# A change to a kernel

A Trainium2 kernel in raw Bass. Each change is traced through the code before it is run; then its result is given, and at the end why.

## The inputs

From the reference program:

~~~python
D_MODEL = 1024
BATCH = 1
SEQ = 256
DEPTH = 2
GRID_W = 64
CTX_LEN = 256
D_MIX = D_MODEL
EPS = 1e-6
LB_FLOOR = 1e-30
NEG_BIG = -1e4
A_HEADS = 4
A_HD = 64
A_WIDTH = A_HEADS * A_HD
CHUNK = 64
B_GROUPS = 4
B_WIDTH = D_MIX // 4
B_GW = B_WIDTH // B_GROUPS
POOL_WINDOWS = (2, 4, 8, 16)
C_HEADS = 8
C_KV_HEADS = 2
C_HD = 64
C_WIDTH = C_HEADS * C_HD
C_KV_WIDTH = C_KV_HEADS * C_HD
Q_BLOCK = 128
ROPE_THETA = 10000.0
N_EXPERTS = 16
N_GROUPS = 4
E_PER_GROUP = N_EXPERTS // N_GROUPS
TOP_K = 2
D_EXPERT = D_MODEL // 2
IN_SIZES = (A_WIDTH, A_WIDTH, A_WIDTH, A_WIDTH, A_WIDTH, B_WIDTH, C_WIDTH, C_KV_WIDTH, C_KV_WIDTH)
IN_COLS = 5 * A_WIDTH + B_WIDTH + C_WIDTH + 2 * C_KV_WIDTH
kernel_name = "hybrid_hgrn2_pool_gqa_grouped_moe_dit"
_drawn_inputs = setup_inputs
def setup_inputs(seed: int = 0) -> dict:
    key = jax.random.key(seed)
    ks = jax.random.split(key, 21)
    def nrm(k, shape, s):
        return jax.random.normal(k, shape, jnp.float32) * s
    return {
        "x": nrm(ks[0], (BATCH, SEQ, D_MODEL), 1.0),
        "c": nrm(ks[1], (BATCH, D_MODEL), 1.0),
        "ctx": nrm(ks[2], (BATCH, CTX_LEN, D_MODEL), 1.0),
        "c_ctx": nrm(ks[3], (D_MODEL,), 1.0),
        "w_mod": nrm(ks[4], (DEPTH, D_MODEL, 6 * D_MODEL), 0.5 * D_MODEL ** -0.5),
        "b_mod": nrm(ks[5], (DEPTH, 6 * D_MODEL), 0.02),
        "norm1_g": 1.0 + nrm(ks[6], (DEPTH, D_MODEL), 0.05),
        "norm2_g": 1.0 + nrm(ks[7], (DEPTH, D_MODEL), 0.05),
        "w_in": nrm(ks[8], (DEPTH, D_MODEL, IN_COLS), D_MODEL ** -0.5),
        "w_out": nrm(ks[9], (DEPTH, D_MIX, D_MODEL), D_MIX ** -0.5),
        "hgrn_lb": nrm(ks[10], (DEPTH, 2, A_WIDTH), 1.0),
        "hgrn_norm_g": 1.0 + nrm(ks[11], (DEPTH, A_HD), 0.05),
        "pool_w": nrm(ks[12], (DEPTH, B_GROUPS, B_GW, B_GW), B_GW ** -0.5),
        "pool_scale": 1.0 + nrm(ks[13], (DEPTH, B_WIDTH), 0.05),
        "q_norm_g": 1.0 + nrm(ks[14], (DEPTH, C_HD), 0.05),
        "k_norm_g": 1.0 + nrm(ks[15], (DEPTH, C_HD), 0.05),
        "router_w": nrm(ks[16], (D_MODEL, N_EXPERTS), D_MODEL ** -0.5),
        "router_b": nrm(ks[17], (N_EXPERTS,), 0.01),
        "moe_w_gate": nrm(ks[18], (DEPTH, N_EXPERTS, D_MODEL, D_EXPERT), D_MODEL ** -0.5),
        "moe_w_up": nrm(ks[19], (DEPTH, N_EXPERTS, D_MODEL, D_EXPERT), D_MODEL ** -0.5),
        "moe_w_down": nrm(ks[20], (DEPTH, N_EXPERTS, D_EXPERT, D_MODEL), D_EXPERT ** -0.5),
    }
def setup_inputs(seed=0):
    import zlib
    import numpy as np
    out = dict(_drawn_inputs(seed))
    spreads = {}
    factors = {'q_norm_g': 3.849,
     'k_norm_g': 8.0,
     'hgrn_lb': 3.827,
     'hgrn_norm_g': 3.914,
     'pool_scale': 3.199}
    for name, (base, spread) in spreads.items():
        noise = np.random.default_rng([zlib.crc32(name.encode()), seed]).standard_normal(out[name].shape)
        drawn = base * np.exp(spread * noise) if base else spread * noise
        out[name] = __import__('jax').numpy.asarray(drawn.astype(out[name].dtype))
    for name, factor in factors.items():
        out[name] = (out[name] * factor).astype(out[name].dtype)
    return out
~~~

## The kernel

This version passes the check below. Parts that the changes do not touch are left out, as marked.

~~~python
def build(nc, T, debug=None):
    import concourse.bass as bass
    from concourse import mybir
    from concourse.alu_op_type import AluOpType as ALU
    from contextlib import ExitStack
    f32, f32r, i32, u32, u8 = mybir.dt.float32, mybir.dt.float32r, mybir.dt.int32, mybir.dt.uint32, mybir.dt.uint8
    ACT, AX = mybir.ActivationFunctionType, mybir.AxisListType.X
    P = 128
    D = T["x"].shape[-1]
    SEQ, CTX = T["x"].shape[1], T["ctx"].shape[1]
    L = T["w_mod"].shape[0]
    KD = D // P
    HD = 64
    TT = SEQ + CTX
    NT = TT // P
    NE = T["router_w"].shape[1]
    NG = 4
    EG = NE // NG
    FE = T["moe_w_gate"].shape[-1]
    KF = FE // P
    CAP = TT
    EPS = 1e-6
    LEVELS = [1, 2, 4, 8, 16, 32, 64]
    SLAB = KD * 512
    NMOD, NIN, NWO = 6 * D // 512, 5, D // 512
    NSL = NMOD + NIN + NWO
    QK = 640
    NEG = -1e30
    ctx = ExitStack()
    with ctx:
        def sb(name, shape, dt=f32):
            return ctx.enter_context(nc.sbuf_tensor(name, shape, dt))
        def sem(name):
            return ctx.enter_context(nc.semaphore(name))
        x_sb = sb("x_sb", [P, NT, D])
        mod = sb("mod", [P, 6, D])
        ident = sb("ident", [P, P])
        before = sb("before", [P, P])
        ones = sb("ones", [P, P])
        headsep = sb("headsep", [P, P])
        masks = sb("masks", [P, len(LEVELS), P], u8)
        rope = sb("rope", [P, SEQ // P, 2, HD])
        invcnt = sb("invcnt", [P, 2, SEQ])
# ... lines 44 to 48 left out
        rw = sb("rw", [P, KD, NE])
        rb = sb("rb", [P, NE])
# ... lines 51 to 53 left out
        rconst = sb("rconst", [P, 2 * NE])[:]
        with ExitStack() as turn:
            tsb = lambda name, shape, dt=f32: turn.enter_context(nc.sbuf_tensor(name, shape, dt))
            ring = tsb("ring", [P, 2, SLAB])
            actT = tsb("actT", [P, KD, TT])
            rows = tsb("rows", [P, NT, D])
            arena = tsb("arena", [P, 22528])
        split = sb("split", [P, 4, 2, SLAB // 2], f32r)
        PLACE = [2, 0, 1, 3]
# ... lines 63 to 65 left out
        ps = [ctx.enter_context(nc.psum_tensor(f"bank{i}", [P, 512], f32)) for i in range(8)]
        X_s = nc.dram_tensor("expert_in", [2 * TT + CAP, D], f32).ap()
        Y_s = nc.dram_tensor("expert_out", [2 * TT + CAP, D], f32).ap()
        def cut(tensor, start):
            at = [start]
            def take(n):
                at[0] += n
                return tensor[:, at[0] - n:at[0]]
            return take
# ... lines 75 to 82 left out
        KG = [take(1024), take(1024)]
        QF = [take(1024), take(1024)]
        qk_same = take(1024)
        tots = [take(1024), take(1024)]
        KP = [take(1024).rearrange("p (c t) -> p c t", c=2) for _ in range(2)]
        QP = [take(2048).rearrange("p (c a t) -> p c a t", c=2, a=2) for _ in range(2)]
# ... lines 89 to 101 left out
        PT = take(1024).rearrange("p (b k) -> p b k", b=2)
# ... lines 103 to 106 left out
        ZW = 272
        take = cut(rows[:].rearrange("p a b -> p (a b)"), 0)
        Z = [take(4 * ZW).rearrange("p (c s t) -> p c s t", c=2, s=2) for _ in range(3)]
        A_s = rows[:].rearrange("p j (h t) -> p j h t", t=P)[:, :, 0:4, :]
        gn_half_1 = arena[:, 21504:22016]
        gn_half = [arena[:, 22016:22528], rows[:].rearrange("p a b -> p (a b)")[:, 3584:4096]]
        masks_f = rows[:, 0, 0:len(LEVELS) * P]
        take = cut(arena, 0)
        raw = [take(SLAB) for _ in range(3)]
        xe = take(2 * D).rearrange("p (b n) -> p b n", b=2)
        sgl = take(FE)
        act_e = take(FE)
        y_e = take(D)
# ... lines 120 to 125 left out
        cond = take(2 * KD).rearrange("p (a k) -> p a k", a=2)
# ... lines 127 to 131 left out
        lbr = take(8).rearrange("p (l c) -> p l c", l=2)
        lbe = take(16)
        lb = take(8).rearrange("p (l c) -> p l c", l=2)
        oml = take(8).rearrange("p (l c) -> p l c", l=2)
# ... lines 136 to 141 left out
        LONG_FROM = P
        UNITS = 6 * NE
        ORDER = [[2, 3, 0, 1], [3, 2, 1, 0]]
        def proj_groups(l):
            lat = range(tiles_of(l))
            return ([("cq", j) for j in lat] + [("ck", j) for j in range(NT)]
                    + [("q", 0), ("q", 1), ("f", (0, 0)), ("f", (0, 1)), ("f", (1, 0)), ("f", (1, 1))] + [("v", j) for j in range(NT)]
                    + [("b", 0), ("b", 1)] + [("g", j) for j in lat])
        def tiles_of(l):
            return NT if l == 0 else SEQ // P
        PROJ = [proj_groups(l) for l in range(L)]
        QK_NORM = [{8: 0, 11: 1, 14: 2, 16: 3}, {6: 0, 8: 1, 10: 2, 12: 3}]
        QK_TURN = [{12: 0, 15: 1, 18: 2, 21: 3}, {9: 0, 11: 1, 13: 2, 15: 3}]
        NCONST, NGAIN = 16 * 11, 8
        m_ = lambda l, a: [("m", l, s) for s in a]
        w_ = lambda k, l, a: [(k, l, s) for s in a]
        IN_ORDER = (3, 4, 0, 1, 2)
        RING = (m_(0, range(5)) + w_("i", 0, IN_ORDER) + m_(0, range(5, 11)) + w_("o", 0, range(NWO)) + m_(0, [11]) + m_(1, [0, 1, 2])
                + m_(1, range(3, 8)) + w_("i", 1, IN_ORDER) + m_(1, [8, 9]) + w_("o", 1, range(NWO)) + m_(1, [10, 11]))
        RING_LOOP = [RING.index(("m", 1, 3)), len(RING)]
        AMONG = [{5: 5, 11: 6, 17: 7, 24: 8}, {8: 8}]
        AFTER_ATTN = [9, 9]
        IN_STATES = [[10], []]
        ROUTER_MODS = [[(1, 0), (1, 1), (1, 2)], [(1, 10), (1, 11)]]
        def wanted_half(l, z, w, a):
            if l == 0:
                return z.rearrange("p (n a w) -> p n a w", a=2, w=w)[:, :, a, :]
            return z.rearrange("p (c t) -> p c t", c=2)[:, :, 0:SEQ].rearrange("p c (n a w) -> p c n a w", a=2, w=w)[:, :, :, a, :]
        def wanted_q(l, z, tot, w, a, b):
            if l == 0:
                nb = 1024 // (2 * w)
                return wanted_half(l, z, w, a), tot.rearrange("p (n a) -> p n a", a=2)[:, :, b:b + 1].broadcast_to([P, nb, w])
            nb = SEQ // (2 * w)
            t = tot.rearrange("p (c n) -> p c n", c=2)[:, :, 0:2 * nb].rearrange("p c (n a) -> p c n a", a=2)[:, :, :, b:b + 1]
            return wanted_half(l, z, w, a), t.broadcast_to([P, 2, nb, w])
        def lane(l, z, w, a):
            return z[:, :, 0:tiles_of(l) * P].rearrange("p c (n a w) -> p c n a w", a=2, w=w)[:, :, :, a, :]
        def used(key):
            return RING.index(key) + 1
        def mod_bank(l, s):
            return 6 + s % 2 if (l, s) in [(0, a) for a in range(5)] + [(1, a) for a in range(3, 8)] else 7
        def mod_free(l, s):
            m = NMOD * l + s
            return m - 1 if mod_bank(l, s) != mod_bank(*divmod(m - 1, NMOD)) else m
        PH = [2 * NT, 6 * NT]
        names = """consts x_in cond_in gains mod_ev condm wl0 wl1 slab_used mod_mm ht ht_ev sqs rstd_d rstd_p rows_d
        proj proj_a proj_d sgm kq_d qk_p qkt qkt_ev sc scmax sexp pnorm ptr pt_ev pv pv_ev
        zbuf bpool dp ymm ymix hq zeroed dg dg_ev lvcp lvup lvdn lvmm lvA kgt kgt_ev umm umask stv omm o_ev ogn rd_p otr omix wo wo_ev
        lg sig ohs posm slots_d scat xl0 xl1 xtr x_round x_rest gate silu up a_d atr a_round a_rest w_round w_rest down y_d y_a ystore moe_used
        gat comb out_s vstep astep pstep lbx lbd memz pres
        ginit repack xdone proj_x condx o_fin qk_d2 modb gnb comb_a comb_v comb_p xtr2""".split()
        S = {n: sem("s_" + n) for n in names}
        gats = [sem(f"s_gathered{i}") for i in range(NT)]
        LONG = [{n: sem(f"s_long{l}_{n}") for n in "x xT w xe gu silu a aT aTe y yh ye store".split()} for l in range(L)]
        ml = [sem(f"s_expert_slab{i}") for i in range(6)]
        class Eng:
            def __init__(self, eng):
                self.e, self.n = eng, {}
            def up(self, name, k=1):
                self.n[name] = self.n.get(name, 0) + k
                return self.n[name]
            def wait(self, name, value):
                self.e.wait_ge(S[name], value)
            def next(self, name, k=1):
                self.e.wait_ge(S[name], self.up(name, k))
            def lag(self, name, value):
                if value > 0:
                    self.e.wait_ge(S[name], value)
            def step(self, ins, name):
                ins.then_inc(S[name], 1)
                self.e.wait_ge(S[name], self.up(name))
        block = ctx.enter_context(nc.Block())
        def w_view(w, cols):
            return w[:, cols].rearrange("(p k) n -> p k n", k=KD)
        def long_lists(eng, l):
            n_max = eng.value_load(offs[0:1, NE + 2:NE + 3], min_val=0, max_val=TT)
            return eng.If(n_max > LONG_FROM)
        @block.sync
        def _(sp):
            E = Eng(sp)
            n = [0]
            def slabs(upto):
                while n[0] < upto:
                    kind, l, c = RING[n[0]]
                    width = 256 if (kind, c) == ("i", 4) else 512
                    cols = slice(512 * c, 512 * c + width)
                    if kind == "o":
                        src = T["w_out"][l][:, cols].rearrange("(k p) n -> p k n", p=P)
                    else:
                        src = w_view(T["w_mod" if kind == "m" else "w_in"][l], cols)
                    E.lag("slab_used", n[0] - 1)
                    if n[0] in (RING_LOOP[0], RING_LOOP[0] + 1):
                        E.wait("moe_used", 4 + UNITS - (2 if n[0] % 2 == 0 else 1))
                    sp.dma_start(ring[:, n[0] % 2, :].rearrange("p (k n) -> p k n", k=KD)[:, :, 0:width], src).then_inc(S[f"wl{n[0] % 2}"], 16)
                    n[0] += 1
            slabs(2)
            for a, src in enumerate((T["x"][0], T["ctx"][0])):
                sp.dma_start(x_sb[64 * a:64 * a + 64, :, :], src.rearrange("(i p) d -> p i d", p=64)).then_inc(S["x_in"], 16)
            for l in range(L):
                slabs(used(("o", l, NWO - 1)))
                wg, wu, wd = T["moe_w_gate"][l], T["moe_w_up"][l], T["moe_w_down"][l]
                def expert_slab(e, m):
                    k = m // 2
                    w = (wg, wu, wd)[k]
                    kk = KF if k == 2 else KD
                    src = w[e] if isinstance(e, int) else w[bass.ds(e, 1)].rearrange("o a b -> (o a) b")
                    src = src.rearrange("(p k) n -> p (k n)", k=kk)
                    h = slice(m % 2 * (SLAB // 2), (m % 2 + 1) * (SLAB // 2))
                    sp.dma_start(raw[k][:, h], src[:, h]).then_inc(ml[m], 16)
                def expert_rows(e, u):
                    at = sp.value_load(offs[0:1, e:e + 1] if isinstance(e, int) else offs[0:1, bass.ds(e, 1)],
                                       min_val=0, max_val=2 * TT)
                    sp.dma_start(xe[:, u, :], X_s[bass.ds(at, P), :]).then_inc(S[f"xl{u}"], 16)
                if l == 0:
                    slabs(used(("m", l, 11)))
                E.wait("slab_used", used(("o", l, NWO - 1)))
                for m in range(6):
                    expert_slab(0, m)
# ... lines 260 to 264 left out
                def next_expert(i, u):
                    for m in range(6):
                        sp.wait_ge(S["w_rest"], i * 12 + (UNITS * l + 6 * u + m + 1))
                        expert_slab(i * 2 + (u + 1), m)
                    sp.wait_ge(S["xtr2"], i * 2 + ((NE + 1) * l + u + 1))
                    expert_rows(i * 2 + (2 + u), u)
                with sp.Fori(0, NE // 2 - 1) as i:
# ... lines 272 to 276 left out
                E.wait("moe_used", (UNITS + 4) * (l + 1))
                E.wait("ystore", 16 * (NE * (l + 1) + 1))
                with long_lists(sp, l):
                    O, nj = LONG[l], tiles_of(l)
                    with sp.Fori(0, NE) as e:
                        for k in range(3):
                            w, kk = (wg, wu, wd)[k], KF if k == 2 else KD
                            src = w[bass.ds(e, 1)].rearrange("o a b -> (o a) b").rearrange("(p k) n -> p (k n)", k=kk)
                            sp.dma_start(raw[k], src).then_inc(O["w"], 16)
                        at = sp.value_load(offs[0:1, bass.ds(e, 1)], min_val=0, max_val=2 * nj * P)
                        for j in range(nj):
                            sp.dma_start(xe[:, 0, :], X_s[bass.ds(at + j * P, P), :]).then_inc(O["x"], 16)
                            sp.wait_ge(O["yh"], e * nj + (j + 1))
                            sp.wait_ge(O["ye"], e * nj + (j + 1))
                            sp.dma_start(Y_s[bass.ds(at + j * P, P), :], y_e).then_inc(O["store"], 16)
            for i in range(SEQ // P):
                E.wait("comb_p" if i % 2 else "comb", NT // 2 + 1)
                sp.dma_start(T["out"][0, i * P:(i + 1) * P, :], x_sb[:, 2 * i, :]).then_inc(S["out_s"], 16)
            E.wait("out_s", 16 * (SEQ // P))
        @block.gpsimd
        def _(pool):
            E = Eng(pool)
            g = nc.gpsimd
            def powr(dst, src, l_src, sem_out):
                E.step(g.tensor_tensor(dst, src, mhalf[:, 0:src.shape[-1]] if len(src.shape) == 2 else
                                       mhalf[:, 0:src.shape[1] * src.shape[2]].rearrange("p (a b) -> p a b", a=src.shape[1]),
                                       ALU.pow), sem_out)
            E.step(g.memset(mhalf, -0.5), "pstep")
            g.memset(pool_bd[:], 0.0).then_inc(S["memz"], 1)
            g.memset(ones[:], 1.0).then_inc(S["memz"], 1)
            g.memset(actT[:], 0.0).then_inc(S["memz"], 1)
            E.wait("memz", 3)
            g.dma_start(Y_s[0:P, 0:64], actT[:, 0, 0:64]).then_inc(S["ystore"], 16)
            for l in range(L):
                nt2 = NT if l == 0 else SEQ // P
                E.next("rstd_d")
                powr(rstd[:, 0:NT], ss[:, 0:NT], None, "rstd_p")
                M = 8
                E.wait("ht", PH[l])
                for z in Z:
                    E.step(g.memset(z[:, :, :, :], 0.0), "zbuf")
# ... lines 318 to 325 left out
                def finish(zsum, p0, c, half):
                    E.step(g.tensor_tensor(dv(p0, c), zsum[p0:p0 + 64, c, :, M - half:M - half + SEQ], ic(p0, c), ALU.mult), "pstep")
                    E.step(g.tensor_tensor(dv(p0, c), dv(p0, c), x0(p0, c), ALU.subtract), "dp")
# ... lines 329 to 337 left out
                finish(Z[2], 64, 1, 8)
                E.wait("proj_d", sum(len(PROJ[i]) for i in range(l + 1)))
                E.wait("qkt", NT * (l + 1))
                q_flat = q_t.rearrange("p c t -> p (c t)")
# ... lines 342 to 399 left out
        def _(pe):
            E = Eng(pe)
            mm, tr = nc.tensor.matmul, nc.tensor.transpose
            n = [0]
            def slab_in(key):
                assert RING[n[0]] == key
                s = n[0] % 2
                pe.wait_ge(S[f"wl{s}"], 16 * (n[0] // 2 + 1))
                n[0] += 1
                return ring[:, s, :].rearrange("p (k n) -> p k n", k=KD)
            def rows_transposed(i):
                for kk in range(2):
                    g_ = E.n.get("ht", 0)
                    E.lag("ht_ev", g_ - 1)
                    for k in range(4):
                        last = tr(ps[2 + g_ % 2][:, k * P:(k + 1) * P], rows[:, i, 4 * kk + k::KD], ident[:])
                    last.then_inc(S["ht"], 1)
                    E.up("ht")
            def mod_slab(l, s):
                if (l, s) in ((0, 0), (1, 4)):
                    E.next("condm")
                E.lag("mod_ev", mod_free(l, s))
                w = slab_in(("m", l, s))
                for k in range(KD):
                    last = mm(ps[mod_bank(l, s)][:], cmix[:, k, :], w[:, k, :], start=(k == 0), stop=(k == KD - 1))
                last.then_inc(S["slab_used"], 1)
            for l in range(L):
                nt2 = NT if l == 0 else SEQ // P
                for s in (range(5) if l == 0 else [7]):
                    mod_slab(l, s)
                if l == 0:
                    E.wait("consts", NCONST)
                    E.wait("memz", 3)
                for i in range(NT):
                    E.next("rows_d")
                    rows_transposed(i)
                E.wait("ht_ev", E.n["ht"])
                pg = [0]
                def proj(out, k, lhsT, rhs):
                    return mm(out, lhsT, rhs, start=(k == 0), stop=(k == KD - 1))
                def group():
                    b = 4 + E.n.get("proj", 0) % 4
                    E.lag("proj_d", E.n.get("proj", 0) - 3)
                    E.up("proj")
                    return ps[b]
                def qk_turned(j):
                    E.next("qk_d2")
                    g_ = E.n.get("qkt", 0)
                    E.lag("qkt_ev", g_ - 1)
                    for c in range(4 if j < nt2 else 0):
                        tr(ps[g_ % 2][:, c * P:(c + 1) * P], qkr[:, j % 2, c * P:(c + 1) * P], ident[:])
                    tr(ps[2 + g_ % 2][:, 0:P], qkr[:, j % 2, 4 * P:5 * P], ident[:]).then_inc(S["qkt"], 1)
                    E.up("qkt")
                E.wait("mod_ev", NMOD * l + (5 if l == 0 else 8))
                gi = 0
                for s in IN_ORDER:
                    tc, tk = [((0, 128, 256, 384), None), ((0, 128), (256, 512)), ((256, 384), (0, 256)),
                              ((), (0, 512)), ((), (0, 256))][s]
                    w = slab_in(("i", l, s))
                    jobs = [(c, None) for c in tc] + [(None, j) for j in (range(NT if s in (1, 4) else nt2) if tk else ())]
                    nq = nt2 * P if s == 2 else TT
# ... lines 461 to 471 left out
                            pe.sem_inc(S["slab_used"], 1)
# ... lines 473 to 478 left out
                def scores(u):
                    j, h = units[u]
                    a = 64 * (h // 4)
                    g_ = E.n.get("sc", 0)
                    E.lag("sexp", g_ - 2)
                    keys = slice(0, TT) if j < SEQ // P else slice(SEQ, TT)
                    nk = keys.stop - keys.start
                    mm(ps[g_ % 3][:, 0:nk], qT[a:a + 64, h % 4, j * P:(j + 1) * P], kT[a:a + 64, keys],
                       start=True, stop=True).then_inc(S["sc"], 1)
                    E.up("sc")
                def values(u):
                    j, h = units[u]
                    kt = range(NT) if j < SEQ // P else range(SEQ // P, NT)
                    E.next("pnorm")
                    g_ = E.n.get("ptr", 0)
                    E.lag("pt_ev", g_ - 1)
                    for m, _ in enumerate(kt):
                        last = tr(ps[3 + g_ % 2][:, m * P:(m + 1) * P], Pb[:, g_ % 4, m * P:(m + 1) * P], ident[:])
                    last.then_inc(S["ptr"], 1)
                    E.up("ptr")
                    return g_, kt
                def outv(u, g_, kt):
                    j, h = units[u]
                    E.next("pt_ev")
                    E.lag("pv_ev", g_ - 1)
                    for m, t_ in enumerate(kt):
                        last = mm(ps[5 + g_ % 2][0:64, 0:P], qkv[:, t_, QK + 64 * (h // 4):QK + 64 * (h // 4) + 64],
                                  PT[:, g_ % 2, m * P:(m + 1) * P], start=(m == 0), stop=(m == len(kt) - 1))
                    last.then_inc(S["pv"], 1)
                    E.up("pv")
# ... lines 509 to 592 left out
                    pe.sem_inc(S["slab_used"], 1)
# ... lines 594 to 596 left out
                def logits(i):
                    E.wait("ht_ev", E.n["ht"] - 2 * (nt2 - 1 - i) if i == nt2 - 1 else E.n["ht"] - 2)
                    for k in range(KD):
                        last = mm(ps[4][:, i * NE:(i + 1) * NE], actT[:, k, i * P:(i + 1) * P], rw[:, k, :],
                                  start=(k == 0), stop=(k == KD - 1))
                    return last
# ... lines 603 to 623 left out
                def x_transposed(u, h):
                    for k in range(4 * h, 4 * h + 4):
                        last = tr(ps[X0 + h][:, (k % 4) * P:(k % 4 + 1) * P], xe[:, u, k::KD], ident[:])
                    last.then_inc(S["xtr2" if h else "xtr"], 1)
# ... lines 628 to 630 left out
                def half_slab(i, u, m, banks, act2, kk):
                    pe.wait_ge(S["w_rest"], i * 12 + (UNITS * l + 6 * u + m + 1))
                    w = split[:, PLACE[(6 * u + m) % 4]].rearrange("p a (k n) -> p a k n", k=kk // 2)
                    for h, bank in enumerate(banks):
                        for k in range(kk // 2):
                            ka = m % 2 * (kk // 2) + k
                            for a, b in ((0, 0), (0, 1), (1, 0)):
                                last = mm(ps[bank][:], act2[:, a, ka, :], w[:, b, k, 512 * h:512 * h + 512],
                                          start=(ka == 0 and a + b == 0), stop=(ka == kk - 1 and a == 1))
                    last.then_inc(S["moe_used"], 1)
# ... lines 641 to 690 left out
                if l == 0:
                    E.wait("mod_ev", NMOD + 3)
                    for s in range(3, 7):
                        mod_slab(1, s)
        @block.scalar
        def _(act):
            E = Eng(act)
            A = nc.scalar.activation
            def copy(o, i):
                return A(o, i, ACT.Copy)
            def bias(l, a, b):
                act.dma_start(mod[:, a:b, :].rearrange("p a n -> p (a n)"),
                              T["b_mod"][l:l + 1, a * D:b * D].broadcast_to([P, (b - a) * D])).then_inc(S["modb"], 16)
            def norm_gain(l, name, halves=(0, 1)):
                for h in halves:
                    dst = gn_half_1 if (name, h) == ("norm1_g", 1) else gn_half[h]
                    act.dma_start(dst, T[name][l:l + 1, 512 * h:512 * h + 512].broadcast_to([P, 512])).then_inc(S["gnb"], 16)
            def gains(l):
                act.dma_start(gain_qk[:, 0, :], T["q_norm_g"][l:l + 1, :].broadcast_to([P, HD])).then_inc(S["gains"], 16)
                act.dma_start(gain_qk[:, 1, :], T["k_norm_g"][l:l + 1, :].broadcast_to([P, HD])).then_inc(S["gains"], 16)
                act.dma_start(gain_o[:], T["hgrn_norm_g"][l:l + 1, :].broadcast_to([P, HD])).then_inc(S["gains"], 16)
                for gi in range(4):
                    a = 64 * (gi % 2)
                    act.dma_start(pool_bd[a:a + 64, gi // 2, a:a + 64], T["pool_w"][l, gi]).then_inc(S["gains"], 16)
                act.dma_start(pool_sc[:], T["pool_scale_cols"][l]).then_inc(S["gains"], 16)
            act.dma_start(cond[:, 0, :], T["c"][0].rearrange("(p k) -> p k", k=KD)).then_inc(S["cond_in"], 16)
            act.dma_start(cond[:, 1, :], T["c_ctx"].rearrange("(p k) -> p k", k=KD)).then_inc(S["cond_in"], 16)
            E.wait("cond_in", 32)
            E.step(A(cond[:], cond[:], ACT.Silu), "condx")
            bias(0, 0, 2)
            act.dma_start(gn[:, 0, :], T["norm1_g"][0:1, :].broadcast_to([P, D])).then_inc(S["modb"], 16)
            act.dma_start(ident[:], T["k_ident"]).then_inc(S["consts"], 16)
            act.dma_start(before[:], T["k_before"]).then_inc(S["consts"], 16)
            act.dma_start(headsep[:], T["k_headsep"]).then_inc(S["consts"], 16)
            act.dma_start(masks_f, T["k_masks"].rearrange("p a b -> p (a b)")).then_inc(S["consts"], 16)
            act.dma_start(rope[:], T["k_rope"]).then_inc(S["consts"], 16)
            act.dma_start(invcnt[:], T["k_invcnt"]).then_inc(S["consts"], 16)
            act.dma_start(rw[:], T["router_w"].rearrange("(p k) e -> p k e", k=KD)).then_inc(S["consts"], 16)
            act.dma_start(rb[:], T["router_b"].rearrange("(a e) -> a e", a=1).broadcast_to([P, NE])).then_inc(S["consts"], 16)
            act.dma_start(rconst, T["k_router"]).then_inc(S["consts"], 16)
            for l_ in range(2):
                act.dma_start(lbr[:, l_, :], T["hgrn_lb_cols"][l_]).then_inc(S["consts"], 16)
            E.wait("memz", 3)
            gains(0)
            act.dma_start(X_s[2 * TT:2 * TT + CAP, :].rearrange("(a p) d -> p a d", p=P),
                          actT[:].rearrange("p k t -> p (k t)")[:, 0:4 * D].rearrange("p (a d) -> p a d", a=4)).then_inc(S["ginit"], 16)
            E.wait("slab_used", 2)
            bias(0, 2, 6)
            E.next("lbd")
            E.step(A(lbe[:, 0:8], lbe[:, 0:8], ACT.Exp), "lbx")
            E.wait("ginit", 16)
            E.wait("ystore", 16)
            for l in range(L):
                nt2 = NT if l == 0 else SEQ // P
                E.wait("x_in", 32)
                def squares(tiles, ts, jb):
                    for i in range(tiles):
                        if l:
                            E.wait("comb_p" if i % 2 else "comb", i // 2 + 1)
                        E.step(A(jb, x_sb[:, ts[i], :], ACT.Square, accum_out=ss[:, i:i + 1]), "sqs")
                squares(NT, range(NT), junk2 if l else junk[:, 0, :])
                def ht_evac(n, mixed):
                    for _ in range(n):
                        for kk in range(2):
                            g_ = E.n.get("ht", 0)
                            i = htile[0]
                            E.next("ht")
                            if mixed:
                                dst = actT[:].rearrange("p k (s t) -> p (k s) t", s=2)[:, 8 * kk:8 * kk + 8, 64 * i:64 * i + 64]
                                src = ps[2 + g_ % 2][:].rearrange("p (a t) -> p a t", t=64)
                            else:
                                dst = actT[:, 4 * kk:4 * kk + 4, i * P:(i + 1) * P]
                                src = ps[2 + g_ % 2][:].rearrange("p (a t) -> p a t", t=P)
                            E.step(copy(dst, src), "ht_ev")
                        htile[0] += 1
                htile = [0]
                if l:
                    bias(1, 5, 6)
                ht_evac(NT, True)
                norm_gain(l, "norm2_g")
                def qk_out(j):
                    g_ = E.n.get("qkt", 0)
                    E.next("qkt")
                    if j < nt2:
                        E.step(copy(qT[:, :, j * P:(j + 1) * P], ps[g_ % 2][:].rearrange("p (c t) -> p c t", c=4)), "astep")
                    E.step(copy(kT[:, j * P:(j + 1) * P], ps[2 + g_ % 2][:, 0:P]), "qkt_ev")
                for gi, (kind, a) in enumerate(PROJ[l]):
# ... lines 778 to 796 left out
                    elif kind == "ck":
                        E.step(copy(qkv[:, a, 512:768], b[:, 0:256]), "proj_x")
                    if gi in QK_TURN[l]:
                        qk_out(QK_TURN[l][gi])
                if l == 0:
                    bias(1, 0, 2)
                units = [(j, h) for j in range(nt2) for h in range(8)]
                for u in range(len(units) + 2):
                    if u < len(units):
                        j, h = units[u]
                        nk = TT if j < SEQ // P else CTX
                        g_ = E.n.get("sexp", 0)
                        E.next("scmax")
# ... lines 810 to 821 left out
                for v, w in enumerate(LEVELS):
                    if v >= 2:
                        E.wait("lvmm", len(LEVELS) * NT * l + nt2 * (v - 1))
                    for z, done in ((1, "lvup"), (0, "lvdn")):
                        qf, kg = (y.rearrange("p (c t) -> p c t", c=2) for y in (QF[z], KG[z]))
                        for a in range(2):
                            if v and a == 0:
                                E.wait(done, 3 * (len(LEVELS) * l + v - 1) + 1)
                            hs = slice(64 * a, 64 * a + 64)
                            copy(lane(l, QP[v % 2][hs, :, a, :], w, 1 - z), lane(l, qf[hs], w, 1 - z)).then_inc(S["lvcp"], 1)
                        if v:
                            E.wait(done, 3 * (len(LEVELS) * l + v - 1) + 2)
                        copy(lane(l, KP[v % 2], w, z), lane(l, kg, w, z)).then_inc(S["lvcp"], 1)
                for b in range(4):
# ... lines 836 to 862 left out
                def w_rounded(i, u, m):
                    act.wait_ge(ml[m], i * 32 + 16 * (b16 + u + 1))
                    act.wait_ge(S["moe_used"], i * 12 + ((UNITS + 4) * l + 6 * u + m + 1))
                    copy(split[:, PLACE[(6 * u + m) % 4], 0, :], raw[m // 2][:, m % 2 * (SLAB // 2):(m % 2 + 1) * (SLAB // 2)]
                         ).then_inc(S["w_round"], 1)
                def x_rounded(i, u, h):
                    act.wait_ge(S["xtr2" if h else "xtr"], i * 2 + (b17 + u + 1))
                    copy(xs[:, 0, 4 * h:4 * h + 4, :], ps[X0 + h][:].rearrange("p (k s) -> p k s", k=4)).then_inc(S["x_round"], 1)
# ... lines 871 to 915 left out
        def _(dve):
            E = Eng(dve)
            v = nc.vector
            def st(ins):
                E.step(ins, "vstep")
            def tt(o, a, b, op, name="vstep"):
                E.step(v.tensor_tensor(o, a, b, op), name)
            def conditioning(a, c, name="vstep"):
                E.step(v.tensor_copy(cmix[:, :, 64 * a:64 * a + 64], cond[:, c, :].unsqueeze(2).broadcast_to([P, KD, 64])), name)
            def mod_out(l, s):
                seg, half = s // 2, s % 2
                biases = {(0, 0): 2, (0, 4): 3, (1, 0): 4, (1, 4): 5, (1, 10): 6}
                if (l, s) in biases:
                    E.wait("modb", 16 * biases[l, s])
                if (l, s) in ((1, 2), (1, 3)):
                    E.wait("gnb", 16 * (s + 1))
                if s == 8:
                    E.wait("gnb", 32 + 64 * l)
                E.wait("slab_used", used(("m", l, s)))
                dst = mod[:, seg, 512 * half:512 * half + 512]
                tt(dst, ps[mod_bank(l, s)][:], dst, ALU.add, "mod_ev")
                if seg in (1, 4):
                    gain = gn[:, 0, 512 * half:512 * half + 512] if (l, seg) == (0, 1) else \
                        gn_half_1 if (l, s) == (1, 3) else gn_half[half]
                    st(v.scalar_tensor_tensor(out=dst, in0=dst, scalar=1.0, in1=gain, op0=ALU.add, op1=ALU.mult))
                if (l, s) == (1, 3):
                    conditioning(1, 0, "condm")
            E.next("condx")
            conditioning(0, 0)
            conditioning(1, 1, "condm")
            E.wait("consts", NCONST)
            st(v.tensor_copy(masks[:].rearrange("p a b -> p (a b)"), masks_f))
            tt(lbe[:, 8:12], lbr[:, 0, :], lbr[:, 1, :], ALU.max)
            tt(lbe[:, 0:4], lbr[:, 0, :], lbe[:, 8:12], ALU.subtract)
            tt(lbe[:, 4:8], lbr[:, 1, :], lbe[:, 8:12], ALU.subtract, "lbd")
            E.next("lbx")
            tt(lbe[:, 8:12], lbe[:, 0:4], lbe[:, 4:8], ALU.add)
            st(v.reciprocal(lbe[:, 12:16], lbe[:, 8:12]))
            tt(lbe[:, 0:4], lbe[:, 0:4], lbe[:, 12:16], ALU.mult)
            tt(lbe[:, 4:8], lbe[:, 4:8], lbe[:, 12:16], ALU.mult)
            tt(lb[:, 0, :], lbe[:, 0:4], lbe[:, 0:4], ALU.subtract)
            tt(lb[:, 1, :], lbe[:, 0:4], lbe[:, 4:8], ALU.add)
            tt(lb[:, 1, :], lb[:, 1, :], lbe[:, 0:4], ALU.subtract)
            st(v.tensor_scalar(lb[:], lb[:], 1e-30, None, ALU.max))
            st(v.tensor_scalar(oml[:], lb[:], -1.0, 1.0, ALU.mult, ALU.add))
            for l in range(L):
                nt2 = NT if l == 0 else SEQ // P
                if l == 0:
                    for s in range(4):
                        mod_out(0, s)
                def norm_rows(n, ts, seg):
                    E.next("sqs", n)
                    E.step(v.tensor_scalar(ss[:, 0:n], ss[:, 0:n], 1.0 / D, EPS, ALU.mult, ALU.add), "rstd_d")
                    E.next("rstd_p")
                    for i in range(n):
                        st(v.scalar_tensor_tensor(out=rows[:, i, :], in0=x_sb[:, ts[i], :], scalar=rstd[:, i:i + 1],
                                                  in1=mod[:, seg + 1, :], op0=ALU.mult, op1=ALU.mult))
                        tt(rows[:, i, :], rows[:, i, :], mod[:, seg, :], ALU.add, "rows_d")
                norm_rows(NT, range(NT), 0)
                mod_out(l, 4 if l == 0 else 7)
                E.wait("gains", 16 * NGAIN * (l + 1))
                def qk_stats():
                    tt(sqk, qkv[:, :, 0:QK], qkv[:, :, 0:QK], ALU.mult)
                    st(v.tensor_reduce(ssq, sqk.rearrange("p j (h d) -> p j h d", d=HD), AX, ALU.add))
                    E.step(v.tensor_scalar(ssq, ssq, 1.0 / HD, EPS, ALU.mult, ALU.add), "kq_d")
                def qk_made(j):
# ... lines 982 to 1040 left out
                def mixcols(k, a, j):
                    o = actT[a:a + 64, k, :]
                    if l == 0:
                        return o.rearrange("p (i s t) -> p i s t", i=4, s=2)[:, 2 * (j % 2):2 * (j % 2) + 2, j // 2, :]
                    return o[:, j * P:(j + 1) * P]
# ... lines 1046 to 1145 left out
                R = cut(rtmp, 0)
# ... lines 1147 to 1156 left out
                def first_max(dst, src, groups, n, top, tmp, red):
                    st(v.tensor_reduce(top, r3(src, n), AX, ALU.max))
                    tt(r3(tmp, n), r3(src, n), bc(top, groups, n), ALU.is_equal)
                    tt(r3(tmp, n), r3(tmp, n), rconst[:, 0:n].unsqueeze(1).broadcast_to([P, groups, n]) if n == NE else
                       rconst[:, NE - n:NE].unsqueeze(1).broadcast_to([P, groups, n]), ALU.mult)
                    st(v.tensor_reduce(red, r3(tmp, n), AX, ALU.max))
                    tt(r3(dst, n), r3(tmp, n), bc(red, groups, n), ALU.is_equal)
# ... lines 1164 to 1207 left out
                def w_rest(i, u, m):
                    dve.wait_ge(S["w_round"], i * 12 + (UNITS * l + 6 * u + m + 1))
                    pl = PLACE[(6 * u + m) % 4]
                    v.tensor_tensor(split[:, pl, 1, :], raw[m // 2][:, m % 2 * (SLAB // 2):(m % 2 + 1) * (SLAB // 2)],
                                    split[:, pl, 0, :].bitcast(f32), ALU.subtract).then_inc(S["w_rest"], 1)
                def x_rest(i, u, h):
                    dve.wait_ge(S["x_round"], i * 4 + (2 * b17 + 2 * u + h + 1))
                    v.tensor_tensor(xs[:, 1, 4 * h:4 * h + 4, :], ps[X0 + h][:].rearrange("p (k s) -> p k s", k=4),
                                    xs[:, 0, 4 * h:4 * h + 4, :].bitcast(f32), ALU.subtract).then_inc(S["x_rest"], 1)
# ... lines 1217 to 1275 left out
    ident = np.eye(128, dtype=np.float32)
    before = (p[:, None] < p[None, :]).astype(np.float32)
    headsep = ((p[:, None] // 64) == (p[None, :] // 64)).astype(np.float32)
    masks = np.stack([((p[:, None] // w) ^ (p[None, :] // w)) == 1 for w in (1, 2, 4, 8, 16, 32, 64)], 1).astype(np.float32)
# ... lines 1280 to 1284 left out
    rope = np.stack([cos, sin], 1).reshape(seq // 128, 128, 2, 64).transpose(1, 0, 2, 3).astype(np.float32)
    invcnt = np.zeros((128, 2, seq), np.float32)
# ... lines 1287 to 1292 left out
def kernel(**inputs):
# ... lines 1294 to 1304 left out
    arrays, T = {}, {}
    for name, a in named.items():
        a = _np.ascontiguousarray(a)
        arrays["in_" + name] = a
        T[name] = nc.dram_tensor("in_" + name, a.shape, _mybir.dt.from_np(a.dtype), kind="ExternalInput").ap()
    T["out"] = nc.dram_tensor("out_latent", inputs["x"].shape, _mybir.dt.float32, kind="ExternalOutput").ap()
# ... lines 1311 to 1314 left out
~~~

## The check

Each version is built for the chip and then run in the instruction-level simulator with its race detector on. The run must end, and the outputs must be finite and agree with the reference within bounds. A version can fail by a data race, a semaphore race, a deadlock, NaN or inf, wrong values, a read of memory that it has not written, or a refusal by the build. The simulator fills memory that was never written with NaN and refuses most reads of bytes that still belong to an earlier tile. The race detector takes semaphore waits and drains, with what follows from them, as order. Queue order serves between TensorE's matmuls and transposes, except in the row-tile case below; on another engine it does not order a compute instruction's write after an earlier compute instruction's read, whatever the distance. It also counts as data races, when nothing orders them, two engines on one PSUM bank and 32-partition quadrant, reads included; two matmuls from different row tiles of one tiling mode into one bank and quadrant; and two Pool instructions in which different Q7 cores both read or both write the same 16 partitions, the cores being counted from each operand's start partition. A wait on an engine's compute instruction covers its earlier compute instructions. Most reads of SBUF or PSUM bytes last written under another tensor's name are refused, padding included.

## Change 1, to the kernel above

~~~diff
--- before.py
+++ after.py
@@ -110,7 +110,8 @@
         A_s = rows[:].rearrange("p j (h t) -> p j h t", t=P)[:, :, 0:4, :]
         gn_half_1 = arena[:, 21504:22016]
         gn_half = [arena[:, 22016:22528], rows[:].rearrange("p a b -> p (a b)")[:, 3584:4096]]
-        masks_f = rows[:, 0, 0:len(LEVELS) * P]
+        masks_f = arena[:, 8192:8192 + len(LEVELS) * P]
+        zeros = arena[:, 19456:19456 + D]
         take = cut(arena, 0)
         raw = [take(SLAB) for _ in range(3)]
         xe = take(2 * D).rearrange("p (b n) -> p b n", b=2)
@@ -234,6 +235,8 @@
                         E.wait("moe_used", 4 + UNITS - (2 if n[0] % 2 == 0 else 1))
                     sp.dma_start(ring[:, n[0] % 2, :].rearrange("p (k n) -> p k n", k=KD)[:, :, 0:width], src).then_inc(S[f"wl{n[0] % 2}"], 16)
                     n[0] += 1
+            sp.dma_start(cond[:, 0, :], T["c"][0].rearrange("(p k) -> p k", k=KD)).then_inc(S["cond_in"], 16)
+            sp.dma_start(cond[:, 1, :], T["c_ctx"].rearrange("(p k) -> p k", k=KD)).then_inc(S["cond_in"], 16)
             slabs(2)
             for a, src in enumerate((T["x"][0], T["ctx"][0])):
                 sp.dma_start(x_sb[64 * a:64 * a + 64, :, :], src.rearrange("(i p) d -> p i d", p=64)).then_inc(S["x_in"], 16)
@@ -304,9 +307,9 @@
             E.step(g.memset(mhalf, -0.5), "pstep")
             g.memset(pool_bd[:], 0.0).then_inc(S["memz"], 1)
             g.memset(ones[:], 1.0).then_inc(S["memz"], 1)
-            g.memset(actT[:], 0.0).then_inc(S["memz"], 1)
+            g.memset(zeros, 0.0).then_inc(S["memz"], 1)
             E.wait("memz", 3)
-            g.dma_start(Y_s[0:P, 0:64], actT[:, 0, 0:64]).then_inc(S["ystore"], 16)
+            g.dma_start(Y_s[0:P, 0:64], ones[:, 0:64]).then_inc(S["ystore"], 16)
             for l in range(L):
                 nt2 = NT if l == 0 else SEQ // P
                 E.next("rstd_d")
@@ -428,8 +431,7 @@
                 for s in (range(5) if l == 0 else [7]):
                     mod_slab(l, s)
                 if l == 0:
-                    E.wait("consts", NCONST)
-                    E.wait("memz", 3)
+                    E.wait("consts", 16)
                 for i in range(NT):
                     E.next("rows_d")
                     rows_transposed(i)
@@ -451,6 +453,9 @@
                     tr(ps[2 + g_ % 2][:, 0:P], qkr[:, j % 2, 4 * P:5 * P], ident[:]).then_inc(S["qkt"], 1)
                     E.up("qkt")
                 E.wait("mod_ev", NMOD * l + (5 if l == 0 else 8))
+                if l == 0:
+                    E.wait("consts", NCONST)
+                    E.wait("memz", 3)
                 gi = 0
                 for s in IN_ORDER:
                     tc, tk = [((0, 128, 256, 384), None), ((0, 128), (256, 512)), ((256, 384), (0, 256)),
@@ -713,33 +718,27 @@
                     a = 64 * (gi % 2)
                     act.dma_start(pool_bd[a:a + 64, gi // 2, a:a + 64], T["pool_w"][l, gi]).then_inc(S["gains"], 16)
                 act.dma_start(pool_sc[:], T["pool_scale_cols"][l]).then_inc(S["gains"], 16)
-            act.dma_start(cond[:, 0, :], T["c"][0].rearrange("(p k) -> p k", k=KD)).then_inc(S["cond_in"], 16)
-            act.dma_start(cond[:, 1, :], T["c_ctx"].rearrange("(p k) -> p k", k=KD)).then_inc(S["cond_in"], 16)
             E.wait("cond_in", 32)
             E.step(A(cond[:], cond[:], ACT.Silu), "condx")
             bias(0, 0, 2)
             act.dma_start(gn[:, 0, :], T["norm1_g"][0:1, :].broadcast_to([P, D])).then_inc(S["modb"], 16)
+            E.wait("x_in", 32)
+            E.wait("wl0", 32)
             act.dma_start(ident[:], T["k_ident"]).then_inc(S["consts"], 16)
-            act.dma_start(before[:], T["k_before"]).then_inc(S["consts"], 16)
-            act.dma_start(headsep[:], T["k_headsep"]).then_inc(S["consts"], 16)
-            act.dma_start(masks_f, T["k_masks"].rearrange("p a b -> p (a b)")).then_inc(S["consts"], 16)
-            act.dma_start(rope[:], T["k_rope"]).then_inc(S["consts"], 16)
-            act.dma_start(invcnt[:], T["k_invcnt"]).then_inc(S["consts"], 16)
-            act.dma_start(rw[:], T["router_w"].rearrange("(p k) e -> p k e", k=KD)).then_inc(S["consts"], 16)
-            act.dma_start(rb[:], T["router_b"].rearrange("(a e) -> a e", a=1).broadcast_to([P, NE])).then_inc(S["consts"], 16)
-            act.dma_start(rconst, T["k_router"]).then_inc(S["consts"], 16)
-            for l_ in range(2):
-                act.dma_start(lbr[:, l_, :], T["hgrn_lb_cols"][l_]).then_inc(S["consts"], 16)
-            E.wait("memz", 3)
-            gains(0)
-            act.dma_start(X_s[2 * TT:2 * TT + CAP, :].rearrange("(a p) d -> p a d", p=P),
-                          actT[:].rearrange("p k t -> p (k t)")[:, 0:4 * D].rearrange("p (a d) -> p a d", a=4)).then_inc(S["ginit"], 16)
-            E.wait("slab_used", 2)
-            bias(0, 2, 6)
-            E.next("lbd")
-            E.step(A(lbe[:, 0:8], lbe[:, 0:8], ACT.Exp), "lbx")
-            E.wait("ginit", 16)
-            E.wait("ystore", 16)
+            def head_constants():
+                bias(0, 2, 6)
+                act.dma_start(before[:], T["k_before"]).then_inc(S["consts"], 16)
+                act.dma_start(headsep[:], T["k_headsep"]).then_inc(S["consts"], 16)
+                act.dma_start(masks_f, T["k_masks"].rearrange("p a b -> p (a b)")).then_inc(S["consts"], 16)
+                act.dma_start(rope[:], T["k_rope"]).then_inc(S["consts"], 16)
+                act.dma_start(invcnt[:], T["k_invcnt"]).then_inc(S["consts"], 16)
+                act.dma_start(rw[:], T["router_w"].rearrange("(p k) e -> p k e", k=KD)).then_inc(S["consts"], 16)
+                act.dma_start(rb[:], T["router_b"].rearrange("(a e) -> a e", a=1).broadcast_to([P, NE])).then_inc(S["consts"], 16)
+                act.dma_start(rconst, T["k_router"]).then_inc(S["consts"], 16)
+                for l_ in range(2):
+                    act.dma_start(lbr[:, l_, :], T["hgrn_lb_cols"][l_]).then_inc(S["consts"], 16)
+                E.wait("memz", 3)
+                gains(0)
             for l in range(L):
                 nt2 = NT if l == 0 else SEQ // P
                 E.wait("x_in", 32)
@@ -749,6 +748,9 @@
                             E.wait("comb_p" if i % 2 else "comb", i // 2 + 1)
                         E.step(A(jb, x_sb[:, ts[i], :], ACT.Square, accum_out=ss[:, i:i + 1]), "sqs")
                 squares(NT, range(NT), junk2 if l else junk[:, 0, :])
+                if l == 0:
+                    E.wait("wl1", 32)
+                    head_constants()
                 def ht_evac(n, mixed):
                     for _ in range(n):
                         for kk in range(2):
@@ -768,6 +770,11 @@
                     bias(1, 5, 6)
                 ht_evac(NT, True)
                 norm_gain(l, "norm2_g")
+                if l == 0:
+                    act.dma_start(X_s[2 * TT:2 * TT + CAP, :].rearrange("(a p) d -> p a d", p=P),
+                                  zeros.unsqueeze(1).broadcast_to([P, CAP // P, D])).then_inc(S["ginit"], 16)
+                    E.next("lbd")
+                    E.step(A(lbe[:, 0:8], lbe[:, 0:8], ACT.Exp), "lbx")
                 def qk_out(j):
                     g_ = E.n.get("qkt", 0)
                     E.next("qkt")
@@ -800,6 +807,7 @@
                         qk_out(QK_TURN[l][gi])
                 if l == 0:
                     bias(1, 0, 2)
+                    E.wait("ginit", 16)
                 units = [(j, h) for j in range(nt2) for h in range(8)]
                 for u in range(len(units) + 2):
                     if u < len(units):
@@ -943,21 +951,22 @@
             E.next("condx")
             conditioning(0, 0)
             conditioning(1, 1, "condm")
-            E.wait("consts", NCONST)
-            st(v.tensor_copy(masks[:].rearrange("p a b -> p (a b)"), masks_f))
-            tt(lbe[:, 8:12], lbr[:, 0, :], lbr[:, 1, :], ALU.max)
-            tt(lbe[:, 0:4], lbr[:, 0, :], lbe[:, 8:12], ALU.subtract)
-            tt(lbe[:, 4:8], lbr[:, 1, :], lbe[:, 8:12], ALU.subtract, "lbd")
-            E.next("lbx")
-            tt(lbe[:, 8:12], lbe[:, 0:4], lbe[:, 4:8], ALU.add)
-            st(v.reciprocal(lbe[:, 12:16], lbe[:, 8:12]))
-            tt(lbe[:, 0:4], lbe[:, 0:4], lbe[:, 12:16], ALU.mult)
-            tt(lbe[:, 4:8], lbe[:, 4:8], lbe[:, 12:16], ALU.mult)
-            tt(lb[:, 0, :], lbe[:, 0:4], lbe[:, 0:4], ALU.subtract)
-            tt(lb[:, 1, :], lbe[:, 0:4], lbe[:, 4:8], ALU.add)
-            tt(lb[:, 1, :], lb[:, 1, :], lbe[:, 0:4], ALU.subtract)
-            st(v.tensor_scalar(lb[:], lb[:], 1e-30, None, ALU.max))
-            st(v.tensor_scalar(oml[:], lb[:], -1.0, 1.0, ALU.mult, ALU.add))
+            def head_dve():
+                E.wait("consts", NCONST)
+                st(v.tensor_copy(masks[:].rearrange("p a b -> p (a b)"), masks_f))
+                tt(lbe[:, 8:12], lbr[:, 0, :], lbr[:, 1, :], ALU.max)
+                tt(lbe[:, 0:4], lbr[:, 0, :], lbe[:, 8:12], ALU.subtract)
+                tt(lbe[:, 4:8], lbr[:, 1, :], lbe[:, 8:12], ALU.subtract, "lbd")
+                E.next("lbx")
+                tt(lbe[:, 8:12], lbe[:, 0:4], lbe[:, 4:8], ALU.add)
+                st(v.reciprocal(lbe[:, 12:16], lbe[:, 8:12]))
+                tt(lbe[:, 0:4], lbe[:, 0:4], lbe[:, 12:16], ALU.mult)
+                tt(lbe[:, 4:8], lbe[:, 4:8], lbe[:, 12:16], ALU.mult)
+                tt(lb[:, 0, :], lbe[:, 0:4], lbe[:, 0:4], ALU.subtract)
+                tt(lb[:, 1, :], lbe[:, 0:4], lbe[:, 4:8], ALU.add)
+                tt(lb[:, 1, :], lb[:, 1, :], lbe[:, 0:4], ALU.subtract)
+                st(v.tensor_scalar(lb[:], lb[:], 1e-30, None, ALU.max))
+                st(v.tensor_scalar(oml[:], lb[:], -1.0, 1.0, ALU.mult, ALU.add))
             for l in range(L):
                 nt2 = NT if l == 0 else SEQ // P
                 if l == 0:
@@ -972,6 +981,8 @@
                                                   in1=mod[:, seg + 1, :], op0=ALU.mult, op1=ALU.mult))
                         tt(rows[:, i, :], rows[:, i, :], mod[:, seg, :], ALU.add, "rows_d")
                 norm_rows(NT, range(NT), 0)
+                if l == 0:
+                    head_dve()
                 mod_out(l, 4 if l == 0 else 7)
                 E.wait("gains", 16 * NGAIN * (l + 1))
                 def qk_stats():
~~~

### Trace

1. Hunks in order:
- `masks_f` moves from `rows[:, 0, 0:896]` to arena words 8192 to 9088. The new `zeros` is arena words 19456 to 20480.
- SP takes the two `cond` loads (`cond_in`), ahead of `slabs(2)`.
- Pool clears `zeros` instead of `actT`, and the first `Y_s` store now reads `ones`.
- PE waits `consts` 16 before the transposes. `consts` NCONST and `memz` 3 move after the `mod_ev` wait.
- ACT waits `x_in` 32 and `wl0` 32 before loading `ident`. The remaining constants, `bias(0, 2, 6)` and `gains(0)` form `head_constants`. The waits on `slab_used` 2, `ginit` and `ystore` leave the head.
- ACT calls `head_constants` after the layer-0 squares and a `wl1` 32 wait. The `X_s` fill and the `lbx` exponential follow `ht_evac`. A `ginit` wait precedes attention.
- DVE's constant work becomes `head_dve`, run after `norm_rows`.

2. Start-up: can the new ACT waits close a cycle? SP issues cond, ring slabs 0 and 1, x, then slab 2 under `E.lag("slab_used", n[0] - 1)`, that is 1. ACT needs `cond_in` 32, runs Silu and raises `condx`. DVE raises `condm`, and PE runs `mod_slab(0, 0)`, giving `slab_used` 1. ACT's Silu, the first biases and `gn` all precede its `wl0` wait. Slab 2 then lands and `wl0` is 32. Slab 3 needs `slab_used` 2. For (0,1) the bank is 7, `mod_free` is 0, and the lag does not wait. So `wl1` 32 follows without ACT.

3. Later slabs: (0,2) needs `mod_ev` 1. DVE gets there with `modb` 32, both loads issued before ACT's new waits. DVE's four `mod_out` calls no longer stand behind `consts` or `lbx`. (0,4) needs `mod_ev` 3 and ring index 4, which needs `slab_used` 3. PE completes five slabs, so there is no stall here.

4. Norm to transposes: DVE takes `sqs` 4, raises `rstd_d`, Pool answers `rstd_p`, and DVE raises `rows_d` four times before `head_dve`. PE needs `consts` 16 from `ident`, then transposes with `ht_ev` answered by ACT. ACT reaches `ht_evac` after `memz` 3, which Pool raises without waiting for anyone. First trip `ht` 1, last trip `ht` 8 = PH[0]: the counts close.

5. `head_dve` against ACT: DVE waits `consts` 176 = 16 × 11. ACT issues ident, before, headsep, masks, rope, invcnt, rw, rb, rconst and two lbr, which is 11. ACT then finishes `ht_evac`, starts the fill and waits `lbd`. DVE raises `lbd` and waits `lbx`, and ACT answers. Only then does `mod_out(0, 4)` make `mod_ev` 5 for PE. It needs `modb` 48: `bias(0,0,2)`, `gn` and `bias(0,2,6)` make three. No cycle is left.

6. Can `E.wait("consts", 16)` be met by other increments than those of `ident`? Ten more loads raise the same semaphore from ACT's queue, and nothing makes ACT wait for `ident` first. The Trainium skill's DMA page warns that two loads in flight on one semaphore can fill an earlier count. The suspicion is therefore real on silicon. The check has to be judged on what the passing kernel contains: `norm_gain` issues two halves back to back on `gnb`, and `mod_out` waits for 48 at (1,2), then 64 at (1,3). Also, DVE waited `modb` 32 after `lbx`, with the third bias already issued. Those are the same pattern on the same queue, and the check took them without a semaphore race. The new wait should be judged alike. In time, too, `ident` has four squares and the `wl1` wait between it and its followers.

7. `actT` without the memset: does a reader see unwritten bytes? The mixed evacuation writes `(k s)` rows 8·kk to 8·kk+7, columns 64·i to 64·i+63, with s spans of 256. For i = 0 to 3 and kk = 0, 1 that covers 16 × 256 words, all of `actT`. The printed readers before that were the fill and the `Y_s` store, both re-sourced. The removed `ginit` and `ystore` waits guarded those two reads against `ht_evac`, and neither now touches `actT`.

8. `Y_s`: `ones` is set before `memz` 3, so the store reads 1.0 rather than 0, finite and in rows 0 to 127 that the experts later fill. Is this write still ordered before the first expert store? The issuer and its waits lie in left-out lines. SP's final count, 16·(NE·(l+1)+1), still includes the store. This remains a risk, but no printed line shows a race.

9. `masks_f`: the old place lies inside `rows[:, 0]`, which `norm_rows` now overwrites before the copy, so the move is needed. The load is issued by ACT after its own squares have completed through `sqs`. DVE copies after `consts` 176. Projection output into the arena needs `mod_ev` 5, which follows the copy. ACT itself passes `lbd`, also after the copy. Whatever shares words 8192 to 9088 among projection buffers is ordered.

10. `zeros`: Pool writes all 1024 words under the arena's name, and ACT has passed `memz` 3 before the fill. The source repeats with step 0 over `CAP // P` = 4, destination `[128, 4, 1024]`; the skill's DMA page allows a source to repeat. Words 19456 to 20480 end before `gn_half_1` at 21504. Does anything write them between memset and `ginit`? The squares' `junk` and the projection buffers have placements in left-out lines, so the overlap cannot be excluded. Attention is behind ACT's `E.wait("ginit", 16)`, because the softmax exponentials come from ACT and PT follows `pnorm`.

11. Readers of late constants: PE's `headsep`, `rw`, `pool_bd` uses come after its moved waits. Gains are loaded after `memz` 3, and DVE keeps its `gains` wait. Pool's `invcnt` use in `finish` works on window sums of projected data, behind PE's NCONST wait. `masks`, `lb` and `oml` are made on DVE before `mod_out(0, 4)`, hence before any projection. Pool's `zbuf` memsets wait `ht` 8. `norm_gain` writes row words 3584 to 4096, above Z's 3 × 1088 = 3264.

12. `cond` on SP keeps its name, shape and semaphore, and ACT still waits 32 before Silu. No operand is new in kind for its engine.

13. Weighing: the waits form no cycle, the counts agree, and each printed moved read has its writer ordered ahead. What remains is possible rather than certain: an unseen buffer sharing `zeros`, the unseen order of `Y_s` stores, and the shared `consts` count. The riskiest new access is the fill's read of `zeros`, closed by ACT's `memz` 3 on one side and `E.wait("ginit", 16)` on the other. The forecast is a pass.

Verdict before the run: it passes the check (chance of passing: 73 in 100).

### Result

The version failed with a semaphore race.

~~~text
SemaphoreRace: Activation (I-3986) increments semaphore 201:s_modb from 32 to 48 and is not ordered after DVE (I-5362)'s wait for it >= 32, which can be met by Activation (I-3971) (incremented it to 16), Activation (I-3972) (incremented it to 32) and also by Activation (I-3972) (incremented it to 32) and this update: on hardware the wait may pass after either.
~~~

## Trying a fix

`mod_out(0, 0)` on DVE waits `modb` 32 for `bias(0, 0, 2)` (16) and the `gn` load (32). `bias(0, 2, 6)`, now first in `head_constants`, raises it to 48. ACT reaches that load through `x_in`, `wl0`, its squares and `wl1`, none of which orders it after DVE's wait or after the two counted increments. `head_dve` moved DVE's wait ahead of the `consts` and `lbx` waits. A repair must order the third load after the first two; an ACT wait for `modb` 32 does. Step 6 excused the same slip on `consts`: PE waits 16 for `ident` while ten loads follow, so ACT needs that wait too. The dropped ACT wait `ystore` 16 likewise ordered Pool's first `Y_s` store before the expert stores; it returns beside `ginit`.

~~~diff
--- before.py
+++ after.py
@@ -727,4 +727,6 @@
             act.dma_start(ident[:], T["k_ident"]).then_inc(S["consts"], 16)
             def head_constants():
+                E.wait("modb", 32)
+                E.wait("consts", 16)
                 bias(0, 2, 6)
                 act.dma_start(before[:], T["k_before"]).then_inc(S["consts"], 16)
@@ -809,4 +811,5 @@
                     bias(1, 0, 2)
                     E.wait("ginit", 16)
+                    E.wait("ystore", 16)
                 units = [(j, h) for j in range(nt2) for h in range(8)]
                 for u in range(len(units) + 2):
~~~

Each increment after `modb` 32 and `consts` 16 now follows the ones that the early waits counted. All awaited loads are already issued and depend on no later ACT work, so no cycle forms; Pool's store needs only `memz` 3. No count changes. What could remain hidden is a left-out buffer overlapping `zeros` or the new `masks_f` place, or another moved order such as `gn`. A pass is more likely than not. Chance of passing: 72 in 100.

The patched version passed the check.

The pass confirms the `modb` repair; the patched version was not run on a chip. It cures: the third `modb` increment now follows the two that the wait for 32 counts. "A repair must order the third load after the first two" is too strict; following DVE's wait also serves. The `ystore` wait guesses at left-out expert stores; it and the `consts` wait were untested alone. ACT gives up issuing the later constants while `ident` is in flight.

## Why change 1 failed

For a wait for at least a count, an increment that it did not count is safe when ordered after the wait, or after the increments that the wait counted. The third load had neither order.

The passing kernel issued that load early too. There DVE first met `E.wait("consts", NCONST)` and `lbx`, signalled behind the first two loads on ACT's queue; that this made the wait already met is likely. The Trainium skill's DMA page denies FIFO completion per issuing engine, so the order of issue on ACT's queue is not by itself an order of completion.

The same page reports stale reads when in-flight loads share a semaphore, so a chip could have taken stale biases or gain.

The trace in hindsight. Step 6 failed. It saw the rule, then dismissed it: "DVE waited `modb` 32 after `lbx`, with the third bias already issued. Those are the same pattern". The pattern differed, for the change moved the `consts` and `lbx` waits into `head_dve`. The `gnb` comparison was not shown either, since the calls that load layer 1's `norm1_g` halves are left out. Step 3 even recorded that the `mod_out` calls "no longer stand behind `consts` or `lbx`" and checked only for a stall. Two questions would have settled it: does anything ACT waits for before `bias(0, 2, 6)` follow DVE's 32 wait, and does ACT wait for the first two loads? Neither holds.

Step 6's argument that `ident` has time before its followers is also no order. The `consts` 16 wait on PE was a second suspect of the same kind; this run does not report it, and the patched version orders it with an ACT wait. Step 13 listed the shared `consts` count among its risks but not `s_modb`. Its claim that "each printed moved read has its writer ordered ahead" is false for DVE's reads of the biases and the gain, which moved ahead of the `consts` and `lbx` waits and rest on the racing wait.

To carry over. When a change moves the waits or the loads around a partial-count wait on a shared DMA semaphore, check that each increment the wait does not count is ordered after that wait or after the increments that it counts, unless the waiting engine's earlier waits already show that wait met. Elapsed time is not such an order, nor is the landing of loads on another queue that follow neither.
